# A change to a kernel

A Trainium2 kernel in Tile. Each change is traced through the code before it is run; then its result is given, and at the end why.

## The inputs

From the reference program:

~~~python
D_MODEL = 1024
BATCH = 1
SEQ = 2048
DEPTH = 2
MEM_LEN = 256
MIX_W = D_MODEL
GROUP_W = MIX_W // 4
N_FOX_HEADS = 4
N_SB_HEADS = 4
N_MLA_HEADS = 4
N_MEM_HEADS = 4
HEAD_DIM = GROUP_W // 4
MLA_Q_RANK = 256
MLA_KV_RANK = 128
MLA_NOPE = HEAD_DIM
MLA_ROPE = 32
MLA_V = GROUP_W // N_MLA_HEADS
ROPE_THETA = 10000.0
BLOCK_Q = 128
LN_EPS = 1e-5
RMS_EPS = 1e-6
FOX_FORGET_BIAS_INIT = 3.0
DEEPNORM_ALPHA = (2 * DEPTH) ** 0.25
DEEPNORM_BETA = (8 * DEPTH) ** -0.25
SPLIT_SIZES = (GROUP_W, GROUP_W, GROUP_W, N_FOX_HEADS,
               GROUP_W, GROUP_W, GROUP_W,
               MLA_Q_RANK, MLA_KV_RANK, MLA_ROPE,
               GROUP_W,
               MIX_W)
IN_COLS = sum(SPLIT_SIZES)
kernel_name = 'hybrid_fox_stickbreak_mla_memory_deepnorm'
_drawn_inputs = setup_inputs
def setup_inputs(seed: int = 0) -> dict:
    key = jax.random.key(seed)
    ks = jax.random.split(key, 18)
    f32 = jnp.float32
    nrm = lambda k, shape: jax.random.normal(k, shape, f32)
    return {
        'x': nrm(ks[0], (BATCH, SEQ, D_MODEL)),
        'mem': nrm(ks[1], (BATCH, MEM_LEN, D_MODEL)),
        'ln_in_g': 1.0 + 0.02 * nrm(ks[2], (D_MODEL,)),
        'ln_in_b': 0.02 * nrm(ks[3], (D_MODEL,)),
        'mem_ln_g': 1.0 + 0.02 * nrm(ks[4], (D_MODEL,)),
        'mem_ln_b': 0.02 * nrm(ks[5], (D_MODEL,)),
        'w_in': nrm(ks[6], (DEPTH, D_MODEL, IN_COLS)) * D_MODEL ** -0.5,
        'b_forget': FOX_FORGET_BIAS_INIT + 0.1 * nrm(ks[7], (DEPTH, N_FOX_HEADS)),
        'mla_q_norm_g': 1.0 + 0.02 * nrm(ks[8], (DEPTH, MLA_Q_RANK)),
        'w_mla_q_up': nrm(ks[9], (DEPTH, MLA_Q_RANK, N_MLA_HEADS * (MLA_NOPE + MLA_ROPE))) * MLA_Q_RANK ** -0.5,
        'mla_kv_norm_g': 1.0 + 0.02 * nrm(ks[10], (DEPTH, MLA_KV_RANK)),
        'w_mla_kv_up': nrm(ks[11], (DEPTH, MLA_KV_RANK, N_MLA_HEADS * (MLA_NOPE + MLA_V))) * MLA_KV_RANK ** -0.5,
        'w_mem_kv': nrm(ks[12], (DEPTH, D_MODEL, 2 * GROUP_W)) * D_MODEL ** -0.5,
        'w_out': nrm(ks[13], (DEPTH, MIX_W, D_MODEL)) * (MIX_W ** -0.5 * DEEPNORM_BETA),
        'ln_g': 1.0 + 0.02 * nrm(ks[14], (DEPTH, D_MODEL)),
        'ln_b': 0.02 * nrm(ks[15], (DEPTH, D_MODEL)),
    }
def setup_inputs(seed=0):
    import zlib
    import numpy as np
    out = dict(_drawn_inputs(seed))
    spreads = {}
    factors = {'mem': 3.798,
     'ln_in_g': 2.77,
     'ln_in_b': 2.906,
     'mem_ln_g': 8.0,
     'mem_ln_b': 8.0,
     'b_forget': 64.0,
     'mla_q_norm_g': 8.0,
     'w_mla_q_up': 3.846,
     'mla_kv_norm_g': 8.0,
     'w_mla_kv_up': 3.198,
     'w_mem_kv': 3.494}
    for name, (base, spread) in spreads.items():
        noise = np.random.default_rng([zlib.crc32(name.encode()), seed]).standard_normal(out[name].shape)
        drawn = base * np.exp(spread * noise) if base else spread * noise
        out[name] = __import__('jax').numpy.asarray(drawn.astype(out[name].dtype))
    for name, factor in factors.items():
        out[name] = (out[name] * factor).astype(out[name].dtype)
    return out
~~~

## The kernel

This version passes the check below.

~~~python
import math
from contextlib import ExitStack
import concourse.bass as bass
import concourse.tile as tile
from concourse import bass_isa, mybir
from concourse.masks import make_identity
from concourse._compat import with_exitstack
F16 = mybir.dt.float16
BF16 = mybir.dt.bfloat16
F32 = mybir.dt.float32
I32 = mybir.dt.int32
AF = mybir.ActivationFunctionType
ALU = mybir.AluOpType
AX = mybir.AxisListType
D = 1024
S = 2048
DEPTH = 2
MEM = 256
P = 128
KC = D // P
NT = S // P
NCH = S // 512
LN_EPS = 1e-5
RMS_EPS = 1e-6
ALPHA = (2 * DEPTH) ** 0.25
HEAD_SCALE = 0.125
MLA_SCALE = 96.0 ** -0.5
EXPM = 0x7F800000
NEG = -1.0e38
C_Q = {"fox": 0, "sb": 772, "mem": 1956}
C_K = {"fox": 256, "sb": 1028}
C_V = {"fox": 512, "sb": 1284}
C_F, C_CQ, C_KR, C_G = 768, 1540, 1924, 2212
E20 = 2.0 ** -20
NSC = 240
TOP = 2.0 ** 15
LN_TOP = 15.0 * math.log(2.0)
PLAN = [["sb0"], ["sb1", "lat"], ["fox0"], ["fox1"], ["mla0", "mem0"], ["mla1", "mem1"]]
KCOF = {"fox": 0, "sb": 2, "mla": 4, "mem": 6}
@with_exitstack
def hybrid_kernel(ctx: ExitStack, tc: tile.TileContext, x, mem, ln_in_g, ln_in_b, mem_ln_g, mem_ln_b,
                  w_in, b_forget, mla_q_norm_g, w_mla_q_up, mla_kv_norm_g, w_mla_kv_up, w_mem_kv,
                  w_out, ln_g, ln_b, cos_t, sin_t, cs_d, out):
    nc = tc.nc
    x = x[0]
    mem = mem[0]
    out = out[0]
    def pool(name, bufs, space=None):
        if space is None:
            return ctx.enter_context(tc.tile_pool(name=name, bufs=bufs))
        return ctx.enter_context(tc.tile_pool(name=name, bufs=bufs, space=space))
    cp = pool("cp", 1)
    hp = pool("hp", NCH)
    kp = pool("kp", 5)
    vp = pool("vp", 5)
    qp = pool("qp", 2)
    stp = pool("stp", 2)
    rawp = pool("rawp", 5)
    wp = pool("wp", 6)
    ptp = pool("ptp", 2)
    sbp = pool("sbp", 9)
    phl = pool("phl", 3)
    gp = pool("gp", 2)
    op = pool("op", 1)
    smp = pool("smp", 12)
    sm2 = pool("sm2", 2)
    scp = pool("scp", 1)
    ps_s = pool("ps_s", 2, bass.MemoryType.PSUM)
    ps_o = pool("ps_o", 2, bass.MemoryType.PSUM)
    ps_p = pool("ps_p", 1, bass.MemoryType.PSUM)
    ps_g = pool("ps_g", 1, bass.MemoryType.PSUM)
    dr = pool("dr", 1, bass.MemoryType.DRAM)
    V, A, G, T = nc.vector, nc.scalar, nc.gpsimd, nc.tensor
    dma = nc.sync.dma_start
    dmaT = nc.sync.dma_start_transpose
    uid = [0]
    def nm(s):
        uid[0] += 1
        return f"{s}_{uid[0]}"
    id_bf = cp.tile([P, P], BF16, name="id_bf")
    make_identity(nc, id_bf)
    id_f = cp.tile([P, P], F32, name="id_f")
    make_identity(nc, id_f)
    masks = {}
    for kind, base in (("c", 0), ("s", -1)):
        m = cp.tile([P, P], BF16, name="mask_" + kind)
        G.memset(m, 0.0)
        G.affine_select(m, m, pattern=[[-1, P]], compare_op=ALU.is_ge, fill=NEG, base=base, channel_multiplier=1)
        masks[kind] = m
    sc_all = scp.tile([P, NSC], F32, name="sc_all")
    sc_at = [0]
    def sc_tile(n=1):
        sc_at[0] += n
        assert sc_at[0] <= NSC
        return sc_all[:, sc_at[0] - n:sc_at[0]]
    def pow2(bound, n=1):
        s, u = sc_tile(n), sc_tile(n)
        V.tensor_scalar(bound, bound, 2.0 ** -90, None, op0=ALU.max)
        V.tensor_scalar(s.bitcast(I32), bound.bitcast(I32), EXPM, EXPM, op0=ALU.bitwise_and, op1=ALU.bitwise_xor)
        V.tensor_scalar(u.bitcast(I32), bound.bitcast(I32), EXPM, None, op0=ALU.bitwise_and)
        V.tensor_scalar(s, s, 2.0 ** 13, None, op0=ALU.mult)
        V.tensor_scalar(u, u, 2.0 ** -14, None, op0=ALU.mult)
        return s, u
    def absmax(dst, src):
        V.tensor_reduce(dst, src, axis=AX.X, op=ALU.max, apply_absolute_value=True)
    def allmax(m, n):
        r = smp.tile([P, 8], F32, name=nm("am"), tag="am", bufs=4)
        G.partition_all_reduce(r[:, :n], m[:, :n], P, bass_isa.ReduceOp.max)
        return r
    def split(hi, lo, src, s, eng=0):
        A.activation(hi, src, AF.Copy, scale=s)
        V.scalar_tensor_tensor(lo, src, s, hi, op0=ALU.mult, op1=ALU.subtract)
    def raw_tile():
        return rawp.tile([P, 512], F32, name=nm("raw"), tag="raw")
    def wprep(srcs):
        raws, res = [], []
        m = smp.tile([P, 8], F32, name=nm("wm"), tag="wm", bufs=4)
        for j, src in enumerate(srcs):
            for a in range(2):
                r = raw_tile()
                dma(r.rearrange("p (k n) -> p k n", n=P), src[a * 512:(a + 1) * 512].rearrange("(k p) n -> p k n", p=P))
                absmax(m[:, 2 * j + a:2 * j + a + 1], r)
                raws.append(r)
        n = len(raws)
        V.tensor_reduce(m[:, 7:8], m[:, :n], axis=AX.X, op=ALU.max)
        b = allmax(m[:, 7:8], 1)
        s, u = pow2(b[:, 0:1])
        for j in range(len(srcs)):
            w = wp.tile([P, 2, KC, P], F16, name=nm("w"), tag="w")
            for a in range(2):
                split(w[:, 0, a * 4:a * 4 + 4], w[:, 1, a * 4:a * 4 + 4],
                      raws[2 * j + a].rearrange("p (k n) -> p k n", n=P), s)
            res.append(w)
        return res, s, u
    def bound_gb(g, b, f):
        m = smp.tile([P, 8], F32, name=nm("gb"), tag="gb", bufs=4)
        absmax(m[:, 0:1], g)
        if b is None:
            V.tensor_scalar(m[:, 2:3], m[:, 0:1], f, None, op0=ALU.mult)
        else:
            absmax(m[:, 1:2], b)
            V.tensor_scalar(m[:, 2:3], m[:, 0:1], m[:, 1:2], f, op0=ALU.add, op1=ALU.mult)
        return pow2(m[:, 2:3])
    def rsqrt(v, n):
        y = smp.tile([P, 8], F32, name=nm("ry"), tag="ry", bufs=4)[:, :n]
        t = smp.tile([P, 8], F32, name=nm("rt"), tag="rt", bufs=4)[:, :n]
        V.tensor_scalar(y.bitcast(I32), v.bitcast(I32), 1, None, op0=ALU.logical_shift_right)
        V.tensor_scalar(y.bitcast(I32), y.bitcast(I32), -1.0, float(0x5F3759DF), op0=ALU.mult, op1=ALU.add)
        for _ in range(4):
            V.scalar_tensor_tensor(t, y, 0.5, y, op0=ALU.mult, op1=ALU.mult)
            V.tensor_tensor(t, t, v, op=ALU.mult)
            V.scalar_tensor_tensor(y, t, 1.5, y, op0=ALU.subtract, op1=ALU.mult)
        V.tensor_copy(v, y)
    def granule(name, shape=(P, 1024), dt=F32):
        return sbp.tile(list(shape), dt, name=nm(name), tag="sb")
    def load_gb(g, b, scaled=True):
        t = [granule("gb"), granule("gb")]
        for a, row in zip(t, (g, b)):
            dma(a, row.partition_broadcast(P))
        if not scaled:
            return t, None, None
        s, u = bound_gb(t[0], t[1], 32.0)
        for a in t:
            V.tensor_scalar(a, a, s, None, op0=ALU.mult)
        return t, s, u
    def layer_norm(xs, gb):
        n = len(xs)
        mv = smp.tile([P, 2, 4], F32, name=nm("mv"), tag="mv", bufs=4)
        for t, xt in enumerate(xs):
            st = sm2.tile([P, 2, 6], F32, name=nm("bst"), tag="bst")
            xv = xt.rearrange("p (a f) -> p a f", a=2)
            for a in range(2):
                V.bn_stats(st[:, a], xv[:, a])
            V.bn_aggr(mv[:, :, t], st)
        V.tensor_scalar(mv[:, 1, :n], mv[:, 1, :n], LN_EPS, None, op0=ALU.add)
        rsqrt(mv[:, 1, :n], n)
        for t, xt in enumerate(xs):
            V.scalar_tensor_tensor(xt, xt, mv[:, 0, t:t + 1], gb[0], op0=ALU.subtract, op1=ALU.mult)
            V.scalar_tensor_tensor(xt, xt, mv[:, 1, t:t + 1], gb[1], op0=ALU.mult, op1=ALU.add)
    def to_T(xt, dst, pool_lo):
        hi, lo, both = hl_tile(D)
        A.copy(hi, xt)
        (G if pool_lo else V).tensor_tensor(lo, xt, hi, op=ALU.subtract)
        dmaT(dst, both)
    def mm3(ps, lw, rw, first=True, last=True):
        n = len(lw)
        for k in range(n):
            (lh, ll), (rh, rl) = lw[k], rw[k]
            T.matmul(ps, lh, rh, start=(first and k == 0), stop=False)
            T.matmul(ps, lh, rl, start=False, stop=False)
            T.matmul(ps, ll, rh, start=False, stop=(last and k == n - 1))
    def stack(ps, s, dst, n=512):
        for h in range(2):
            src = ps[h * 64:(h + 1) * 64, :n]
            sh = s if isinstance(s, float) else s[h * 64:(h + 1) * 64]
            A.activation(dst[0:64, h, :n], src, AF.Copy, scale=sh)
            V.scalar_tensor_tensor(dst[64:128, h, :n], src, sh, dst[0:64, h, :n], op0=ALU.mult, op1=ALU.subtract)
    def q_stack(ps, s, dst):
        stack(ps, s, dst[:, :, 0])
        dma(dst[0:64, :, 1], dst[64:128, :, 0])
        dma(dst[64:128, :, 1], dst[0:64, :, 0])
    def wops(w):
        return [(w[:, 0, k], w[:, 1, k]) for k in range(KC)]
    memTd = dr.tile([P, 2, KC, MEM], F16, name="memTd")
    def mem_prologue():
        gb, s, u = load_gb(mem_ln_g, mem_ln_b)
        mt2 = ptp.tile([P, 2, KC, MEM], F16, name=nm("memT"), tag="pt")
        mt = [mt2[:, 0], mt2[:, 1]]
        for t in range(2):
            xt = granule("mx")
            dma(xt, mem[t * P:(t + 1) * P])
            layer_norm([xt], gb)
            to_T(xt, mt2[:, :, :, t * P:(t + 1) * P], True)
        dma(memTd, mt2)
        return s, u
    def scores(kind, h, i, b, qs, ks, qr, kr):
        n = min(1024, (i + 1) * P - 1024 * b)
        ps = ps_s.tile([P, 1024], F32, name=nm("s"), tag="s")
        subs = [(c, min(512, n - 512 * (c - 2 * b))) for c in (2 * b, 2 * b + 1) if n > 512 * (c - 2 * b)]
        j = i % 4
        npass = 3 if kind == "mla" else 2
        for v in range(npass):
            for c, m in subs:
                o = (c - 2 * b) * 512
                last = v == npass - 1 and c != i // 4
                if v < 2:
                    T.matmul(ps[:, o:o + m], qs[:, h, v, j * P:(j + 1) * P], ks[c][:, h, :m],
                             start=(v == 0), stop=last)
                else:
                    T.matmul(ps[:, o:o + m], qr[:, h, j * P:(j + 1) * P], kr[:, c * 4:c * 4 + m // P, :],
                             start=False, stop=last)
        if b == i // 8:
            o = (i - 8 * b) * P
            T.matmul(ps[:, o:o + P], id_bf, masks["s" if kind == "sb" else "c"], start=False, stop=True)
        return ps, n
    def pcol(pt, a, k, kb, j0):
        c1 = 16 + a * kb[1] + k
        if j0:
            return pt[:, c1, :]
        c0 = a * kb[0] + k
        return pt[:, c0:c1 + 1:c1 - c0, :]
    def hl_tile(n):
        t = phl.tile([P, 2048], F16, name=nm("hl"), tag="phl")
        return t[:, :n], t[:, n:2 * n], t[:, :2 * n]
    def emit_T(both, n, pt, j):
        dmaT(pt[:, 16 * j:16 * j + 2 * (n // P), :], both)
    def softmax_tile(kind, h, i, j, qs, ks, qr, kr, fb, sc, nsc, su):
        sm = smp.tile([P, 8], F32, name=nm("sm"), tag="sm", bufs=12)
        nb = i // 8 + 1
        n_all = (i + 1) * P
        at = []
        for b in range(nb):
            ps, n = scores(kind, h, i, b, qs, ks, qr, kr)
            t = granule("sb")[:, :n]
            if kind == "fox":
                V.tensor_tensor_reduce(t, ps[:, :n], fb[b][:, :n], 1.0, -3.0e38, ALU.add, ALU.max, sm[:, b:b + 1])
            else:
                V.tensor_scalar(t, ps[:, :n], 1.0, None, op0=ALU.mult, op1=ALU.max, accum_out=sm[:, b:b + 1])
            at.append(t)
        if nb == 2:
            V.tensor_tensor(sm[:, 0:1], sm[:, 0:1], sm[:, 1:2], op=ALU.max)
        V.tensor_scalar(sm[:, 2:3], sm[:, 0:1], nsc, LN_TOP, op0=ALU.mult, op1=ALU.add)
        col = h * 4 + i % 4
        for b, t in enumerate(at):
            A.activation(t, t, AF.Exp, scale=sc, bias=sm[:, 2:3], accum_out=su[:, b, col:col + 1])
        def half(b, pt):
            t = at[b]
            n = min(1024, n_all - 1024 * b)
            hi, lo, both = hl_tile(n)
            A.copy(hi, t)
            (G if j else V).tensor_tensor(lo, t, hi, op=ALU.subtract)
            emit_T(both, n, pt, j)
        return half
    def stick_tile(h, i, j, qs, ks, sc, nsc):
        carry = [None]
        def half(b, pt):
            ps, n = scores("sb", h, i, b, qs, ks, None, None)
            keep, w = granule("kp")[:, :n], granule("sg")[:, :n]
            A.activation(keep, ps[:, :n], AF.Sigmoid, scale=nsc)
            A.activation(w, ps[:, :n], AF.Sigmoid, scale=sc)
            cy = TOP if carry[0] is None else carry[0]
            V.tensor_tensor_scan(keep[:, ::-1], keep[:, ::-1], keep[:, ::-1], cy, op0=ALU.mult, op1=ALU.bypass)
            G.tensor_scalar(w[:, n - 1:n], w[:, n - 1:n], cy, 1.0, op0=ALU.mult, op1=ALU.mult)
            G.tensor_tensor(w[:, :n - 1], w[:, :n - 1], keep[:, 1:n], op=ALU.mult)
            if b:
                ct = smp.tile([P, 8], F32, name=nm("cy"), tag="cy", bufs=8)
                V.tensor_copy(ct[:, 0:1], keep[:, 0:1])
                carry[0] = ct[:, 0:1]
            hi, lo, both = hl_tile(n)
            A.copy(hi, w)
            V.tensor_tensor(lo, w, hi, op=ALU.subtract)
            emit_T(both, n, pt, j)
        return half
    def gate_sig(w, u, c, hops_c):
        ps = ps_g.tile([P, 512], F32, name=nm("pg"), tag="g")
        mm3(ps, wops(w), hops_c)
        sg = gp.tile([P, 512], F32, name=nm("sg"), tag="sg")
        A.activation(sg, ps, AF.Sigmoid, scale=u)
        V.scalar_tensor_tensor(sg, ps, 2.0 ** -50, sg, op0=ALU.mult, op1=ALU.mult)
        return sg
    def gate_tanh(w, u2, c, hops_c):
        ps = ps_g.tile([P, 512], F32, name=nm("pg"), tag="g")
        mm3(ps, wops(w), hops_c)
        sg = gp.tile([P, 512], F32, name=nm("sg"), tag="sg")
        A.activation(sg, ps, AF.Tanh, scale=u2)
        V.scalar_tensor_tensor(sg, sg, 1.0, ps, op0=ALU.add, op1=ALU.mult)
        return sg
    def norm_gate(sg, su, nb):
        if nb == 2:
            V.tensor_tensor(su[:, 0], su[:, 0], su[:, 1], op=ALU.add)
        V.reciprocal(su[:, 0], su[:, 0])
        rx = stp.tile([P, 4, 2, 64], F32, name=nm("rx"), tag="hilo")
        A.activation(rx, su[:, 0].rearrange("p (h t o) -> p t h o", h=2, o=1).broadcast_to([P, 4, 2, 64]),
                     AF.Copy, scale=2.0 ** -36)
        rb = ps_g.tile([P, 512], F32, name=nm("rb"), tag="g")
        for t in range(4):
            T.transpose(rb[:, t * P:(t + 1) * P], rx[:, t].rearrange("p h d -> p (h d)"), id_f)
        V.tensor_tensor(sg, sg, rb, op=ALU.mult)
    def half_sum(o, og, h):
        own, other = (o[h * 64:(h + 1) * 64], o[64 - h * 64:128 - h * 64])
        dst = og[h * 64:(h + 1) * 64]
        A.copy(dst, other)
        V.tensor_tensor(dst, own, dst, op=ALU.add)
    def emit_g(og, sg, dst):
        G.tensor_tensor(og, og, sg, op=ALU.mult)
        for u in range(2):
            src = og[:, u * 256:(u + 1) * 256]
            gh = op.tile([P, 2, 256], F16, name=nm("gh"), tag="gh")
            A.copy(gh[:, 0], src)
            G.tensor_tensor(gh[:, 1], src, gh[:, 0], op=ALU.subtract)
            dma(dst[:, :, u * 256:(u + 1) * 256], gh)
    def layer(l, hT, s_h, u_h, s_m, u_m, ah):
        gd = dr.tile([KC, P, 2, S], F16, name=f"gd{l}")
        fds = dr.tile([2, 2, S], F32, name=f"fds{l}")
        ctd = dr.tile([NCH, P, 3, 2, 512], F16, name=f"ctd{l}")
        krd = dr.tile([P, NT, P], F16, name=f"krd{l}")
        fd = dr.tile([4, S], F32, name=f"fd{l}")
        fld = dr.tile([4, S], F32, name=f"fld{l}")
        U_G = sc_tile(8)
        W = w_in[l]
        info = {}
        def hops(c, kcs=range(KC)):
            return [(hT[c][:, 0, k, :], hT[c][:, 1, k, :]) for k in kcs]
        def htile(c, t):
            return [(hT[c][:, 0, k, t * P:(t + 1) * P], hT[c][:, 1, k, t * P:(t + 1) * P]) for k in range(KC)]
        def S_of(s, u, s_x, u_x):
            S_, U_ = sc_tile(), sc_tile()
            V.tensor_scalar(S_, s, s_x, E20, op0=ALU.mult, op1=ALU.mult)
            V.tensor_scalar(U_, u, u_x, 2.0 ** 20, op0=ALU.mult, op1=ALU.mult)
            return S_, U_
        def latent():
            gqk = raw_tile()[:, :384]
            dma(gqk[:, 0:256], mla_q_norm_g[l].partition_broadcast(P))
            dma(gqk[:, 256:384], mla_kv_norm_g[l].partition_broadcast(P))
            s_cq, u_cq = bound_gb(gqk[:, 0:256], None, 16.0)
            s_ck, u_ck = bound_gb(gqk[:, 256:384], None, 16.0)
            V.tensor_scalar(gqk[:, 0:256], gqk[:, 0:256], s_cq, None, op0=ALU.mult)
            V.tensor_scalar(gqk[:, 256:384], gqk[:, 256:384], s_ck, None, op0=ALU.mult)
            (w1, w2), s1, u1 = wprep([W[:, C_CQ:C_CQ + P], W[:, C_CQ + P:C_CQ + 2 * P]])
            (w3,), s3, u3 = wprep([W[:, C_CQ + 2 * P:C_CQ + 3 * P]])
            rawt = raw_tile()[:, :288].rearrange("p (k n) -> p k n", n=36)
            dma(rawt[:, :, 0:32], W[:, C_KR:C_KR + 32].rearrange("(k p) n -> p k n", p=P))
            dma(rawt[:, :, 32:36], W[:, C_F:C_F + 4].rearrange("(k p) n -> p k n", p=P))
            m = smp.tile([P, 8], F32, name=nm("wm"), tag="wm", bufs=4)
            absmax(m[:, 0:1], rawt.rearrange("p k n -> p (k n)"))
            b = allmax(m, 1)
            s4, u4 = pow2(b[:, 0:1])
            w4 = kp.tile([P, 2, KC, 36], F16, name=nm("w4"), tag="k")
            split(w4[:, 0], w4[:, 1], rawt, s4)
            uu = sc_tile(2)
            V.tensor_scalar(uu[:, 0:1], u1, u_h, None, op0=ALU.mult)
            V.tensor_scalar(uu[:, 1:2], u3, u_h, None, op0=ALU.mult)
            S_kr, U_kr = S_of(s4, u4, s_h, u_h)
            u_f = sc_tile()
            V.tensor_scalar(u_f, u4, u_h, None, op0=ALU.mult)
            info["lat"] = (s_cq, u_cq, s_ck, u_ck, S_kr, U_kr)
            for c in range(NCH):
                raws = [granule("craw", (P, 2, 384)) for _ in range(2)]
                raw = [raws[t // 2][:, t % 2] for t in range(4)]
                kf = op.tile([P, 4, 36], F32, name=nm("kf"), tag="kf")
                ss = smp.tile([P, 8], F32, name=nm("ss"), tag="ss", bufs=4)
                for t in range(4):
                    ps = ps_p.tile([P, 512], F32, name=nm("pl"), tag="p")
                    ho = htile(c, t)
                    for w, o, n in ((w1, 0, 128), (w2, 128, 128), (w3, 256, 128), (w4, 384, 36)):
                        mm3(ps[:, o:o + n], ho, [(w[:, 0, k], w[:, 1, k]) for k in range(KC)])
                    A.copy(raw[t], ps[:, :384])
                    A.copy(kf[:, t], ps[:, 384:420])
                    junk = stp.tile([P, 256], F32, name=nm("junk"), tag="hilo")
                    A.activation(junk, ps[:, 0:256], AF.Square, scale=uu[:, 0:1], accum_out=ss[:, 2 * t:2 * t + 1])
                    A.activation(junk[:, :128], ps[:, 256:384], AF.Square, scale=uu[:, 1:2],
                                 accum_out=ss[:, 2 * t + 1:2 * t + 2])
                ssv = ss.rearrange("p (t a) -> p a t", a=2)
                V.tensor_scalar(ssv[:, 0], ssv[:, 0], 1.0 / 256, RMS_EPS, op0=ALU.mult, op1=ALU.add)
                V.tensor_scalar(ssv[:, 1], ssv[:, 1], 1.0 / 128, RMS_EPS, op0=ALU.mult, op1=ALU.add)
                rsqrt(ss, 8)
                V.tensor_scalar(ssv[:, 0], ssv[:, 0], uu[:, 0:1], None, op0=ALU.mult)
                V.tensor_scalar(ssv[:, 1], ssv[:, 1], uu[:, 1:2], None, op0=ALU.mult)
                cT = ptp.tile([P, 3, 2, 512], F16, name=nm("cT"), tag="pt")
                for t in range(4):
                    V.scalar_tensor_tensor(raw[t][:, 0:256], raw[t][:, 0:256], ss[:, 2 * t:2 * t + 1],
                                           gqk[:, 0:256], op0=ALU.mult, op1=ALU.mult)
                    V.scalar_tensor_tensor(raw[t][:, 256:384], raw[t][:, 256:384], ss[:, 2 * t + 1:2 * t + 2],
                                           gqk[:, 256:384], op0=ALU.mult, op1=ALU.mult)
                    hl = phl.tile([P, 3, 2, P], F16, name=nm("chl"), tag="phl")
                    rv = raw[t].rearrange("p (b n) -> p b n", b=3)
                    A.copy(hl[:, :, 0], rv)
                    V.tensor_tensor(hl[:, :, 1], rv, hl[:, :, 0], op=ALU.subtract)
                    dmaT(cT.rearrange("p b a s -> p (b a) s")[:, :, t * P:(t + 1) * P],
                         hl.rearrange("p b a n -> p (b a n)"))
                dma(ctd[c], cT)
                kt = phl.tile([P, 4, P], F16, name=nm("krt"), tag="phl")
                x1, x2 = kf[:, :, 0:16], kf[:, :, 16:32]
                cst = op.tile([P, 2, 4, 16], F32, name=nm("cst"), tag="gh")
                dma(cst[:, 0], cos_t[:, 4 * c:4 * c + 4])
                dma(cst[:, 1], sin_t[:, 4 * c:4 * c + 4])
                cb, sb_ = cst[:, 0], cst[:, 1]
                rt = stp.tile([P, 4, 4, 16], F32, name=nm("rrt"), tag="hilo")
                V.tensor_tensor(rt[:, :, 0], x1, cb, op=ALU.mult)
                V.tensor_tensor(rt[:, :, 1], x2, sb_, op=ALU.mult)
                V.tensor_tensor(rt[:, :, 2], x1, sb_, op=ALU.mult)
                V.tensor_tensor(rt[:, :, 3], x2, cb, op=ALU.mult)
                V.tensor_tensor(rt[:, :, 0], rt[:, :, 0], rt[:, :, 1], op=ALU.subtract)
                V.tensor_tensor(rt[:, :, 1], rt[:, :, 2], rt[:, :, 3], op=ALU.add)
                rr = rt[:, :, 0:2].rearrange("p t a d -> p t (a d)")
                A.activation(kt[:, :, 0:32], rr, AF.Copy, scale=E20)
                V.scalar_tensor_tensor(kt[:, :, 64:96], rr, E20, kt[:, :, 0:32], op0=ALU.mult, op1=ALU.subtract)
                V.tensor_copy(kt[:, :, 32:64], kt[:, :, 0:32])
                V.tensor_copy(kt[:, :, 96:128], kt[:, :, 64:96])
                krT = phl.tile([P, 4, P], F16, name=nm("krT"), tag="phl")
                dmaT(krT, kt.rearrange("p t d -> p (t d)"))
                dma(krd[:, 4 * c:4 * c + 4], krT)
                pf = ps_p.tile([P, 512], F32, name=nm("pf"), tag="p")
                for t in range(4):
                    T.transpose(pf[0:4, t * P:(t + 1) * P], kf[:, t, 32:36], id_f)
                fl = stp.tile([4, 512], F32, name=nm("fl"), tag="hilo")
                A.activation(fl, pf[0:4], AF.Copy, scale=u_f[0:4])
                dma(fld[:, c * 512:(c + 1) * 512], fl)
                yield
        def mla_up(p):
            s_cq, u_cq, s_ck, u_ck, S_kr, U_kr = info["lat"]
            rq = raw_tile()[:, :384].rearrange("p (k h d) -> p k h d", k=2, h=2)
            dma(rq.rearrange("p k h d -> p k (h d)"),
                w_mla_q_up[l][:, p * 192:(p + 1) * 192].rearrange("(k p) n -> p k n", p=P))
            rk = raw_tile()[:, :256].rearrange("p (h t d) -> p h t d", h=2, t=2)
            dma(rk.rearrange("p h t d -> p (h t d)"), w_mla_kv_up[l][:, p * 256:(p + 1) * 256])
            m = smp.tile([P, 8], F32, name=nm("wm"), tag="wm", bufs=4)
            absmax(m[:, 0:1], rq.rearrange("p k h d -> p (k h d)"))
            absmax(m[:, 1:2], rk.rearrange("p h t d -> p (h t d)"))
            b = allmax(m, 2)
            ss, us = pow2(b[:, 0:2], 2)
            w = wp.tile([P, 2048], F16, name=nm("w"), tag="w")
            wq = w[:, 0:1024].rearrange("p (a k n) -> p a k n", a=2, k=2)
            wk = w[:, 1024:1536].rearrange("p (a t n) -> p a t n", a=2, t=2)
            for lo, hi, at, d in ((0, 64, 0, 64), (64, 96, 128, 32), (80, 96, 192, 32), (64, 80, 208, 32)):
                n = hi - lo
                for k in range(2):
                    o = at - 192 if at >= 192 else 0
                    base = min(at, 192)
                    dst = [wq[:, a, k, base:base + 2 * d].rearrange("p (h d) -> p h d", h=2)[:, :, o:o + n] for a in range(2)]
                    split(dst[0], dst[1], rq[:, k, :, lo:hi], ss[:, 0:1])
            for t in range(2):
                dst = [wk[:, a, t].rearrange("p (h d) -> p h d", h=2) for a in range(2)]
                split(dst[0], dst[1], rk[:, :, t], ss[:, 1:2])
            S_q, U_q = S_of(ss[:, 0:1], us[:, 0:1], s_cq, u_cq)
            S_k, U_k = S_of(ss[:, 1:2], us[:, 1:2], s_ck, u_ck)
            a_n, a_r, sc, nsc = (sc_tile() for _ in range(4))
            V.tensor_scalar(a_n, S_kr, U_k, 1.0, op0=ALU.mult, op1=ALU.min)
            V.tensor_scalar(a_n, a_n, E20, None, op0=ALU.mult)
            V.tensor_scalar(a_r, S_k, U_kr, 1.0, op0=ALU.mult, op1=ALU.min)
            V.tensor_scalar(a_r, a_r, E20, None, op0=ALU.mult)
            V.tensor_tensor(sc, U_k, U_kr, op=ALU.max)
            V.tensor_scalar(sc, sc, U_q, MLA_SCALE, op0=ALU.mult, op1=ALU.mult)
            return wq, wk, a_n, a_r, sc, nsc, U_k
        def mla_chunk(c, wq, wk, a_n, a_r, qs):
            cT = []
            for b in range(3):
                t = raw_tile().bitcast(F16).rearrange("p (a s) -> p a s", a=2)
                dma(t, ctd[c, :, b])
                cT.append((t[:, 0], t[:, 1]))
            ps = ps_p.tile([P, 512], F32, name=nm("pk"), tag="p")
            mm3(ps, [(wk[:, 0, 0], wk[:, 1, 0])], cT[2:])
            kst = kp.tile([P, 2, 512], F16, name=nm("k"), tag="k")
            stack(ps, E20, kst)
            ps = ps_p.tile([P, 512], F32, name=nm("pq"), tag="p")
            mm3(ps, [(wq[:, 0, k, 0:128], wq[:, 1, k, 0:128]) for k in range(2)], cT[:2])
            q_stack(ps, a_n, qs)
            cs = raw_tile()
            dma(cs, cs_d[:, c * 512:(c + 1) * 512])
            ps = ps_p.tile([P, 512], F32, name=nm("pr"), tag="p")
            mm3(ps, [(wq[:, 0, k, 128:256], wq[:, 1, k, 128:256]) for k in range(2)], cT[:2])
            V.tensor_tensor(cs, ps, cs, op=ALU.mult)
            rr = stp.tile([64, 512], F32, name=nm("rr"), tag="hilo")
            V.tensor_tensor(rr, cs[0:64], cs[64:128], op=ALU.add)
            qr = wp.tile([P, 2, 512], F16, name=nm("qr"), tag="w")
            for h in range(2):
                src = rr[h * 32:(h + 1) * 32]
                A.activation(qr[0:32, h], src, AF.Copy, scale=a_r[h * 32:(h + 1) * 32])
                V.scalar_tensor_tensor(qr[32:64, h], src, a_r[h * 32:(h + 1) * 32], qr[0:32, h],
                                       op0=ALU.mult, op1=ALU.subtract)
            dma(qr[64:128], qr[0:64])
            ps = ps_p.tile([P, 512], F32, name=nm("pv"), tag="p")
            for t in range(4):
                mm3(ps[:, t * P:(t + 1) * P], [tuple(x[:, t * P:(t + 1) * P] for x in cT[2])],
                    [(wk[:, 0, 1], wk[:, 1, 1])])
            return kst, qr, v_evac(ps)
        def v_evac(ps):
            vt = vp.tile([P, 4, 2, P], F16, name=nm("v"), tag="v")
            src = ps.rearrange("p (a d) -> p a d", d=64)
            dv = vt.rearrange("p t h d -> p (t h) d")
            A.activation(dv[:, :, 0:64], src, AF.Copy, scale=E20)
            V.scalar_tensor_tensor(dv[:, :, 64:128], src, E20, dv[:, :, 0:64], op0=ALU.mult, op1=ALU.subtract)
            return vt
        def forget():
            f_all = ptp.tile([4, S], F32, name=nm("fall"), tag="pt")
            dma(f_all, fld)
            bf = scp.tile([4, 1], F32, name=nm("bf"), tag=nm("bf"))
            dma(bf, b_forget[l].rearrange("(h o) -> h o", o=1))
            A.activation(f_all, f_all, AF.Identity, bias=bf)
            t = ptp.tile([4, S], F32, name=nm("ft"), tag="pt")
            A.activation(t, f_all, AF.Abs)
            A.activation(t, t, AF.Exp, scale=-1.0)
            A.activation(t, t, AF.Ln, bias=1.0)
            V.scalar_tensor_tensor(f_all, f_all, 0.0, t, op0=ALU.min, op1=ALU.subtract)
            V.tensor_tensor_scan(f_all, f_all, f_all, 0.0, op0=ALU.add, op1=ALU.bypass)
            dma(fd, f_all)
        U_V = [None] * KC
        u_g8 = sc_tile(8)
        def gate_w(kc):
            (w,), s, u = wprep([W[:, C_G + kc * P:C_G + (kc + 1) * P]])
            V.tensor_scalar(u_g8[:, kc:kc + 1], u, u_h, None, op0=ALU.mult)
            u2 = sc_tile()
            V.tensor_scalar(u2, u_g8[:, kc:kc + 1], 0.5, None, op0=ALU.mult)
            return w, u2
        def pair(kind, p):
            kc = KCOF[kind] + p
            ks, vs = [], []
            kr = None
            if kind == "mla":
                wq, wk, a_n, a_r, sc, nsc, U_v = mla_up(p)
                kr = granule("kr", (P, NT, P), F16)
                dma(kr, krd)
            else:
                (wq,), sq, uq = wprep([W[:, C_Q[kind] + p * P:C_Q[kind] + (p + 1) * P]])
                S_q, U_q = S_of(sq, uq, s_h, u_h)
                if kind == "mem":
                    (wk,), sk, uk = wprep([w_mem_kv[l][:, p * P:(p + 1) * P]])
                    (wv,), sv, uv = wprep([w_mem_kv[l][:, 256 + p * P:256 + (p + 1) * P]])
                    sx, ux = s_m, u_m
                else:
                    (wk,), sk, uk = wprep([W[:, C_K[kind] + p * P:C_K[kind] + (p + 1) * P]])
                    (wv,), sv, uv = wprep([W[:, C_V[kind] + p * P:C_V[kind] + (p + 1) * P]])
                    sx, ux = s_h, u_h
                S_k, U_k = S_of(sk, uk, sx, ux)
                S_v, U_v = S_of(sv, uv, sx, ux)
                sc, nsc = sc_tile(), sc_tile()
                V.tensor_scalar(sc, U_q, U_k, HEAD_SCALE, op0=ALU.mult, op1=ALU.mult)
            V.tensor_scalar(nsc, sc, -1.0, None, op0=ALU.mult)
            U_V[kc] = U_v
            if kind == "fox":
                isc = sc_tile()
                V.tensor_scalar(isc, S_q, S_k, -8.0, op0=ALU.mult, op1=ALU.mult)
                if p == 0:
                    forget()
                f2 = stp.tile([32, P], F32, name=nm("f2"), tag="hilo")
                dma(f2, fd[2 * p:2 * p + 2, :].rearrange("h (r n) -> (h r) n", n=P))
                V.tensor_scalar(f2, f2, isc[0:32], None, op0=ALU.mult)
                dma(fds[p].rearrange("h (r n) -> (h r) n", n=P), f2)
            if kind == "mem":
                mT2 = ptp.tile([P, 2, KC, MEM], F16, name=nm("memT"), tag="pt")
                dma(mT2, memTd)
                mT = [mT2[:, 0], mT2[:, 1]]
                mo = [(mT[0][:, k], mT[1][:, k]) for k in range(KC)]
                ps = ps_p.tile([P, 512], F32, name=nm("pk"), tag="p")
                mm3(ps[:, :MEM], wops(wk), mo)
                km = kp.tile([P, 2, 512], F16, name=nm("k"), tag="k")
                stack(ps, E20, km, MEM)
                vm = vp.tile([P, 4, 2, P], F16, name=nm("v"), tag="v")
                ps = ps_p.tile([P, 512], F32, name=nm("pv"), tag="p")
                for t in range(2):
                    mm3(ps[:, t * P:(t + 1) * P], [(a[:, t * P:(t + 1) * P], b[:, t * P:(t + 1) * P]) for a, b in mo], wops(wv))
                src = ps[:, :256].rearrange("p (a d) -> p a d", d=64)
                dv = vm.rearrange("p t h d -> p (t h) d")[:, 0:4]
                A.activation(dv[:, :, 0:64], src, AF.Copy, scale=E20)
                V.scalar_tensor_tensor(dv[:, :, 64:128], src, E20, dv[:, :, 0:64], op0=ALU.mult, op1=ALU.subtract)
            wg, u2 = gate_w(kc)
            for c in range(NCH):
                qs = qp.tile([P, 2, 2, 512], F16, name=nm("q"), tag="q")
                qr = None
                if kind == "mla":
                    kst, qr, vt = mla_chunk(c, wq, wk, a_n, a_r, qs)
                    ks.append(kst)
                    vs.append(vt)
                else:
                    if kind != "mem":
                        ps = ps_p.tile([P, 512], F32, name=nm("pk"), tag="p")
                        mm3(ps, wops(wk), hops(c))
                        kst = kp.tile([P, 2, 512], F16, name=nm("k"), tag="k")
                        stack(ps, E20, kst)
                        ks.append(kst)
                    ps = ps_p.tile([P, 512], F32, name=nm("pq"), tag="p")
                    mm3(ps, wops(wq), hops(c))
                    q_stack(ps, E20, qs)
                    if kind != "mem":
                        ps = ps_p.tile([P, 512], F32, name=nm("pv"), tag="p")
                        for t in range(4):
                            mm3(ps[:, t * P:(t + 1) * P], htile(c, t), wops(wv))
                        vs.append(v_evac(ps))
                if kind == "sb":
                    sg = gate_sig(wg, u_g8[:, kc:kc + 1], c, hops(c))
                else:
                    sg = gate_tanh(wg, u2, c, hops(c))
                og = op.tile([P, 512], F32, name=nm("og"), tag="og")
                if kind != "sb":
                    su = smp.tile([P, 2, 8], F32, name=nm("su"), tag="su", bufs=4)
                for h in range(2):
                    o = ps_o.tile([P, 512], F32, name=nm("o"), tag="o")
                    if kind == "mem":
                        ps = ps_s.tile([P, 1024], F32, name=nm("s"), tag="s")
                        for j in range(4):
                            for v in range(2):
                                T.matmul(ps[:, j * 256:(j + 1) * 256], qs[:, h, v, j * P:(j + 1) * P], km[:, h, :MEM],
                                         start=(v == 0), stop=(v == 1))
                        psv = ps.rearrange("p (j k) -> p j k", j=4)
                        sm = sm2.tile([P, 8], F32, name=nm("smm"), tag="smm")
                        V.tensor_reduce(sm[:, 0:4], psv, axis=AX.X, op=ALU.max)
                        V.tensor_scalar(sm[:, 4:8], sm[:, 0:4], nsc, LN_TOP, op0=ALU.mult, op1=ALU.add)
                        pe = granule("pe", (P, 4, MEM))
                        for j in range(4):
                            A.activation(pe[:, j], psv[:, j], AF.Exp, scale=sc, bias=sm[:, 4 + j:5 + j],
                                         accum_out=su[:, 0, h * 4 + j:h * 4 + j + 1])
                        hl = phl.tile([P, 2, 4, MEM], F16, name=nm("hl"), tag="phl")
                        A.copy(hl[:, 0], pe)
                        (G if h else V).tensor_tensor(hl[:, 1], pe, hl[:, 0], op=ALU.subtract)
                        pt = ptp.tile([P, 2, 4, 2, P], F16, name=nm("pt"), tag="pt")
                        dmaT(pt.rearrange("p a j k q -> p (a j k) q"), hl.rearrange("p a j n -> p (a j n)"))
                        for n, (a, k) in enumerate(((0, 0), (1, 0), (1, 1), (0, 1))):
                            r0, r1 = (64 * k, 64 * k + 64) if a else (0, 128)
                            T.matmul(o[r0:r1], vm[:, k, h, 0:r1 - r0], pt[:, a, :, k, :], start=(n == 0), stop=(n == 3))
                        half_sum(o, og, h)
                        continue
                    fb = []
                    if kind == "fox":
                        for b in range(c // 2 + 1):
                            n = min(1024, (c + 1) * 512 - 1024 * b)
                            f = granule("fb")
                            dma(f[:, :n], fds[p, h:h + 1, b * 1024:b * 1024 + n].partition_broadcast(P))
                            fb.append(f)
                    for g in (2 * c, 2 * c + 1):
                        nb = (2 * g + 1) // 8 + 1
                        halves = []
                        for j in range(2):
                            i = 2 * g + j
                            if kind == "sb":
                                halves.append(stick_tile(h, i, j, qs, ks, sc, nsc))
                            else:
                                halves.append(softmax_tile(kind, h, i, j, qs, ks, qr, kr, fb, sc, nsc, su))
                        nk = 2 * g + 2
                        oc = (g % 2) * 256
                        bs = list(range(nb - 1, -1, -1)) if kind == "sb" else list(range(nb))
                        seq = []
                        for b in bs:
                            kk = range(8 * b, min(nk, 8 * b + 8))
                            seq.append([(1, k) for k in kk] + [(0, k) for k in kk])
                        full = (0, 8 * bs[0])
                        seq[0].remove(full)
                        seq[0].insert(0, full)
                        total, n = sum(len(q) for q in seq), 0
                        for b, sq in zip(bs, seq):
                            pt = ptp.tile([P, 32, P], F16, name=nm("pt"), tag="pt")
                            kb = [min(8, 2 * g + 1 + j - 8 * b) for j in range(2)]
                            for f in halves:
                                f(b, pt)
                            for a, k in sq:
                                j0 = 0 if k <= 2 * g else 1
                                r0, r1 = (64 * (k % 2), 64 * (k % 2) + 64) if a else (0, 128)
                                n += 1
                                T.matmul(o[r0:r1, oc + j0 * P:oc + 256], vs[k // 4][:, k % 4, h, 0:r1 - r0],
                                         pcol(pt, a, k % 8, kb, j0),
                                         start=(n == 1), stop=(n == total))
                    half_sum(o, og, h)
                if kind != "sb":
                    norm_gate(sg, su, 2 if kind != "mem" and c >= 2 else 1)
                emit_g(og, sg, gd[kc, :, :, c * 512:(c + 1) * 512])
                yield
        for group in PLAN:
            gens = [latent() if g == "lat" else pair(g[:-1], int(g[-1])) for g in group]
            for _ in range(NCH):
                for g in gens:
                    next(g)
        for kc in range(KC):
            V.tensor_scalar(U_G[:, kc:kc + 1], U_V[kc], u_g8[:, kc:kc + 1], 2.0 ** 35, op0=ALU.mult, op1=ALU.mult)
        last = l == DEPTH - 1
        s_n = u_n = None
        if last:
            gb = load_gb(ln_g[l], ln_b[l], False)[0]
        else:
            o_at, sc_at[0] = sc_at[0], 16
            gb, s_n, u_n = load_gb(ln_g[l], ln_b[l])
            al = alpha_of(u_n)
            assert sc_at[0] <= 32
            sc_at[0] = o_at
        mx = smp.tile([P, 2, 8], F32, name=nm("wmx"), tag="wmx", bufs=1)
        for k in range(KC):
            for a in range(2):
                r = raw_tile()
                dma(r, w_out[l][k * P:(k + 1) * P, a * 512:(a + 1) * 512])
                absmax(mx[:, a, k:k + 1], r)
        V.tensor_tensor(mx[:, 0], mx[:, 0], mx[:, 1], op=ALU.max)
        V.tensor_tensor(mx[:, 0], mx[:, 0], U_G, op=ALU.mult)
        V.tensor_reduce(mx[:, 1, 0:1], mx[:, 0], axis=AX.X, op=ALU.max)
        b = allmax(mx[:, 1], 1)
        s_o, u_o = pow2(b[:, 0:1])
        fk = sc_tile(8)
        V.tensor_scalar(fk, U_G, s_o, None, op0=ALU.mult)
        wo = []
        for k in range(KC):
            if k < 4:
                if k % 2 == 0:
                    w2 = ptp.tile([P, 2, 2, D], F16, name=nm("wo"), tag="pt")
                w = w2[:, k % 2]
            else:
                w = granule("wo", (P, 2, D), F16)
            for a in range(2):
                r = raw_tile()
                dma(r, w_out[l][k * P:(k + 1) * P, a * 512:(a + 1) * 512])
                split(w[:, 0, a * 512:(a + 1) * 512], w[:, 1, a * 512:(a + 1) * 512], r, fk[:, k:k + 1])
            wo.append(w)
        hTn = None
        ahn = None
        if not last:
            hTn = [None] * NCH
            ahn = dr.tile([S, D], F32, name=f"ah{l + 1}")
        def load_gc(c2):
            gc = [wp.tile([P, KC, 256], F16, name=nm("gc"), tag="w") for _ in range(2)]
            for a in range(2):
                dma(gc[a], gd[:, :, a, c2 * 256:(c2 + 1) * 256].rearrange("k p t -> p k t"))
            return gc
        gcs = load_gc(0)
        for c2 in range(NT // 2):
            gc, ys = gcs, []
            for t in range(2):
                ts_ = slice((2 * c2 + t) * P, (2 * c2 + t + 1) * P)
                yt = granule("yt")
                dma(yt, ah[ts_, :])
                ps = ps_s.tile([P, 1024], F32, name=nm("y"), tag="s")
                for k in range(KC):
                    for a, b2 in ((0, 0), (0, 1), (1, 0)):
                        for n in range(2):
                            T.matmul(ps[:, n * 512:(n + 1) * 512], gc[a][:, k, t * P:(t + 1) * P],
                                     wo[k][:, b2, n * 512:(n + 1) * 512],
                                     start=(k == 0 and a == 0 and b2 == 0), stop=(k == KC - 1 and a == 1))
                V.scalar_tensor_tensor(yt, ps, u_o, yt, op0=ALU.mult, op1=ALU.add)
                ys.append(yt)
            if c2 + 1 < NT // 2:
                gcs = load_gc(c2 + 1)
            layer_norm(ys, gb)
            for t in range(2):
                tt = 2 * c2 + t
                if last:
                    dma(out[tt * P:(tt + 1) * P, :], ys[t])
                else:
                    finish_h(ys[t], tt, al, hTn, ahn, pool_lo=True)
        if last:
            return None
        return hTn, s_n, u_n, ahn
    def alpha_of(u):
        al = sc_tile()
        V.tensor_scalar(al, u, ALPHA, None, op0=ALU.mult)
        return al
    def finish_h(yt, tt, al, hTn, ahn, pool_lo=False):
        c, j = tt // 4, tt % 4
        if j == 0:
            hTn[c] = hp.tile([P, 2, KC, 512], F16, name=nm("hT"), tag="hT")
        to_T(yt, hTn[c][:, :, :, j * P:(j + 1) * P], pool_lo)
        A.activation(yt, yt, AF.Copy, scale=al)
        dma(ahn[tt * P:(tt + 1) * P, :], yt)
    gb, s_h, u_h = load_gb(ln_in_g, ln_in_b)
    al = alpha_of(u_h)
    hT = [None] * NCH
    ah = dr.tile([S, D], F32, name="ah0")
    for t2 in range(NT // 2):
        xs = [granule("xt") for _ in range(2)]
        for t in range(2):
            dma(xs[t], x[(2 * t2 + t) * P:(2 * t2 + t + 1) * P, :])
        layer_norm(xs, gb)
        for t in range(2):
            finish_h(xs[t], 2 * t2 + t, al, hT, ah, pool_lo=True)
    s_m, u_m = mem_prologue()
    for l in range(DEPTH):
        sc_at[0] = 32
        r = layer(l, hT, s_h, u_h, s_m, u_m, ah)
        if r is not None:
            hT, s_h, u_h, ah = r
_INS = ['x', 'mem', 'ln_in_g', 'ln_in_b', 'mem_ln_g', 'mem_ln_b', 'w_in', 'b_forget', 'mla_q_norm_g',
        'w_mla_q_up', 'mla_kv_norm_g', 'w_mla_kv_up', 'w_mem_kv', 'w_out', 'ln_g', 'ln_b']
_OUTS = [((1, 2048, 1024), 'float32')]
def _rope_tables():
    import numpy as np
    half = 16
    inv = (10000.0 ** (-np.arange(half) / half)).astype(np.float32)
    ang = np.arange(S, dtype=np.float32)[:, None] * inv[None, :]
    cos = np.cos(ang.astype(np.float64)).astype(np.float32)
    sin = np.sin(ang.astype(np.float64)).astype(np.float32)
    tok = lambda a: np.ascontiguousarray(a.reshape(NT, P, half).transpose(1, 0, 2))
    c2 = np.concatenate([cos, cos], axis=1).T
    s2 = np.concatenate([-sin, sin], axis=1).T
    return tok(cos), tok(sin), np.ascontiguousarray(np.concatenate([c2, c2, s2, s2], axis=0))
def kernel(**inputs):
    import numpy as _np
    import concourse.bacc as _bacc
    import concourse.tile as _tile
    from concourse import mybir as _mybir
    from concourse.bass_utils import run_bass_kernel_spmd as _run
    nc = _bacc.Bacc("TRN2", target_bir_lowering=False, num_devices=1)
    arrays, args = {}, []
    named = [(f"in_{n}_dram", _np.ascontiguousarray(inputs[n])) for n in _INS]
    named += list(zip(("cos_t", "sin_t", "cs_d"), _rope_tables()))
    for name, a in named:
        arrays[name] = a
        args.append(nc.dram_tensor(name, a.shape, _mybir.dt.from_np(a.dtype), kind="ExternalInput").ap())
    for i, (shape, dtype) in enumerate(_OUTS):
        dt = _mybir.dt.from_np(_np.dtype(dtype))
        args.append(nc.dram_tensor(f"out_{i}_dram", shape, dt, kind="ExternalOutput").ap())
    with _tile.TileContext(nc, schedule_with_timeline_sim=True) as tc:
        hybrid_kernel(tc, *args)
    r = _run(nc, [arrays], core_ids=[0])
    got = tuple(r.results[0][f"out_{i}_dram"] for i in range(len(_OUTS)))
    return got[0]
~~~

## The check

Each version is built for the chip and then run in the instruction-level simulator with its race detector on. The run must end, and the outputs must be finite and agree with the reference within bounds. A version can fail by a data race, a semaphore race, a deadlock, NaN or inf, wrong values, a read of memory that it has not written, or a refusal by the build. The simulator fills memory that was never written with NaN and refuses most reads of bytes that still belong to an earlier tile. Tile gives a tile its slot at its first write; tiles of one tag take their slots in the order in which the code first writes them, while other ready work may be reordered; a deadlock over slots is found when the kernel is built. The race detector takes semaphore waits and drains, with what follows from them, as order. Queue order serves between TensorE's matmuls and transposes, except in the row-tile case below; on another engine it does not order a compute instruction's write after an earlier compute instruction's read, whatever the distance. It also counts as data races, when nothing orders them, two engines on one PSUM bank and 32-partition quadrant, reads included; two matmuls from different row tiles of one tiling mode into one bank and quadrant; and two Pool instructions in which different Q7 cores both read or both write the same 16 partitions, the cores being counted from each operand's start partition. A wait on an engine's compute instruction covers its earlier compute instructions. Most reads of SBUF or PSUM bytes last written under another tensor's name are refused, padding included.

## Change 1, to the kernel above

~~~diff
--- before.py
+++ after.py
@@ -67,8 +67,7 @@
     scp = pool("scp", 1)
     ps_s = pool("ps_s", 2, bass.MemoryType.PSUM)
     ps_o = pool("ps_o", 2, bass.MemoryType.PSUM)
-    ps_p = pool("ps_p", 1, bass.MemoryType.PSUM)
-    ps_g = pool("ps_g", 1, bass.MemoryType.PSUM)
+    ps_p = pool("ps_p", 2, bass.MemoryType.PSUM)
     dr = pool("dr", 1, bass.MemoryType.DRAM)
     V, A, G, T = nc.vector, nc.scalar, nc.gpsimd, nc.tensor
     dma = nc.sync.dma_start
@@ -292,14 +291,14 @@
             emit_T(both, n, pt, j)
         return half
     def gate_sig(w, u, c, hops_c):
-        ps = ps_g.tile([P, 512], F32, name=nm("pg"), tag="g")
+        ps = ps_p.tile([P, 512], F32, name=nm("pg"), tag="p")
         mm3(ps, wops(w), hops_c)
         sg = gp.tile([P, 512], F32, name=nm("sg"), tag="sg")
         A.activation(sg, ps, AF.Sigmoid, scale=u)
         V.scalar_tensor_tensor(sg, ps, 2.0 ** -50, sg, op0=ALU.mult, op1=ALU.mult)
         return sg
     def gate_tanh(w, u2, c, hops_c):
-        ps = ps_g.tile([P, 512], F32, name=nm("pg"), tag="g")
+        ps = ps_p.tile([P, 512], F32, name=nm("pg"), tag="p")
         mm3(ps, wops(w), hops_c)
         sg = gp.tile([P, 512], F32, name=nm("sg"), tag="sg")
         A.activation(sg, ps, AF.Tanh, scale=u2)
@@ -312,7 +311,7 @@
         rx = stp.tile([P, 4, 2, 64], F32, name=nm("rx"), tag="hilo")
         A.activation(rx, su[:, 0].rearrange("p (h t o) -> p t h o", h=2, o=1).broadcast_to([P, 4, 2, 64]),
                      AF.Copy, scale=2.0 ** -36)
-        rb = ps_g.tile([P, 512], F32, name=nm("rb"), tag="g")
+        rb = ps_p.tile([P, 512], F32, name=nm("rb"), tag="p")
         for t in range(4):
             T.transpose(rb[:, t * P:(t + 1) * P], rx[:, t].rearrange("p h d -> p (h d)"), id_f)
         V.tensor_tensor(sg, sg, rb, op=ALU.mult)
~~~

### Trace

1. The diff, hunk by hunk.
- Hunk 1: pool `ps_g` (1 buf, tag "g") is removed; `ps_p` goes from 1 to 2 bufs, tag "p".
- Hunk 2: the `pg` tile of `gate_sig` and of `gate_tanh`, [128, 512] fp32, moves to `ps_p`, tag "p".
- Hunk 3: `rb` in `norm_gate`, [128, 512] fp32, moves to `ps_p`, tag "p".
No instruction is added or removed; there are no hand-written semaphores.

2. PSUM space. The Trainium skill, "PSUM — Partial Sum Buffer", gives 8 banks of 2 KiB per partition. `ps_s`: 2 × 4096 B = 8192. `ps_o`: 2 × 2048 = 4096. `ps_p`: 2 × 2048 = 4096. Total 16384 B, 8 banks exactly. Before: 8192 + 4096 + 2048 + 2048, the same. All tag "p" tiles (`pl`, `pf`, `pk`, `pq`, `pr`, `pv`, `pg`, `rb`) are [P, 512] F32, one bank each. `ps_g` is named on four lines only, all four in the diff.

3. Slot order of tag "p", by first write.
- sb0, chunk 0: pk, pq, pv, pg; no `rb`.
- Group sb1 + lat, per chunk: pk, pq, pv, pg, then pl × 4, pf.
- fox0, chunk c: pk, pq, pv, pg, rb, then pk of c+1.
- Group mla0 + mem0, chunk 0: pk, pq, pr, pv, pg, rb; then mem setup pk, pv; then pq, pg, rb. Chunks 1 to 3: pk, pq, pr, pv, pg, rb, pq, pg, rb.

4. Can a "p" tile be held across later "p" tiles that its readers need? Last readers:
- pk: `stack(ps, E20, kst)`, directly after `mm3`.
- pq: `stack` inside `q_stack`; the two DMAs read SBUF only.
- pr: `V.tensor_tensor(cs, ps, cs, op=ALU.mult)`.
- pv: the two ops of `v_evac`, and for the mem setup the same two ops written inline.
- pg: `V.scalar_tensor_tensor(sg, ps, 2.0 ** -50, sg, ...)` or `V.scalar_tensor_tensor(sg, sg, 1.0, ps, ...)`; the function returns `sg`, an SBUF tile.
- rb: `V.tensor_tensor(sg, sg, rb, op=ALU.mult)`.
- pl, pf: the ScalarE copies and Squares, then `fl`.
Every one is read to the end before the code names the next "p" tile. No tile crosses a `yield`.

5. Does the new ordering close a cycle? `rb` of chunk c needs `su`, so all the scores and Exps of chunk c. Now pk(c+1) cannot be first written before rb(c). Attention of chunk c reads `qs`, `ks[0..c]`, `vs[0..c]`, all from earlier "p" tiles; nothing of chunk c+1. Last trip, fox c=3: pk, pq, pv, pg, rb, then fox1's pk(0). The cost is lost overlap.

6. Readers that wait on SBUF slots while holding a bank. pg's Activation needs a `gp` "sg" slot (2 bufs), freed by `emit_g` two chunks back in code order. pk needs a `kp` slot (5 bufs): mla ks[0..3] plus `km` is 5; in sb1 + lat, four plus `w4` is 5. mla1's first `kst` needs a slot freed by the last mla0 or mem0 reads, earlier in the code. pr's reader needs the `raw` tile `cs`, unchanged. Each new edge (slot release, tag order) runs from earlier code to later code, and the plain program order needs one "p" slot at a time. No cycle follows.

7. Accumulation bits. `pg` may land in a bank last written by transposes (`rb`, `pf`) or by grouped matmuls (pv, pl). Does it add onto stale data? `start=(first and k == 0)` on the first matmul covers 128 partitions × 512 columns and overwrites. For pv, each t group starts, runs all its k and stops before t+1 starts, and matmuls run in program order; a later start clears bits, not data, of finished columns. The mem pk writes `ps[:, :MEM]` with start set.

8. Transposes into a bank last used by matmuls. `rb[:, t * P:(t + 1) * P]`, t = 0..3, fp32, fill columns 0 to 511 on 128 partitions. The flag that `T.transpose` sets is not in the printed lines. Stale set bits would matter only without a first flag; `rb` following `pg` in one bank and `pf` following `pl` already met fully set bits on every trip, so the shared tag creates no stale set bits that `rb` had not already met.

9. Unwritten reads. `pg` and `rb` are fully written under their own name before reading. Partial tiles read only what they write: pl columns 0 to 419, `pf[0:4]`, mem pk `:n` = 256, mem pv `ps[:, :256]`.

10. Bank conflicts. Two live tiles occupy different banks. On slot reuse the first matmul waits for the release, which depends on all ScalarE and VectorE readers. Inside `pg` the VectorE read depends on the ScalarE result through `sg`. All matmuls into "p" contract over 128 partitions, so no two row tiles share a bank. Each VectorE op keeps one PSUM tensor input.

11. Weighing. Space is exact, bits are reset, and no read is uncovered. The riskiest new access is a TensorE write of pk(c+1) or `pg` into the bank just held by `rb` or pv; it is closed by the release after `V.tensor_tensor(sg, sg, rb, op=ALU.mult)` or after the two ops of `v_evac`, and by `start=(first and k == 0)`. A slot deadlock from the scheduler's choices is the remaining small risk. The version is expected to pass.

Verdict before the run: it passes the check (chance of passing: 90 in 100).

### Result

The version deadlocked.

~~~text
DeadlockException: Deadlock detected!
Tile w_484_3155 (needed by I-3156, InstActivation from kernel.py::110) is waiting for a slot of tag 'w' of pool 'wp' (bufs=6); all of that tag's slots are held by w_404_2659, w_409_2681, w_414_2701, w_419_2727, w_478_3130, w_479_3135.
Tile raw_830_6725 (needed by I-6726, InstDMACopy from kernel.py::120) is waiting for a slot of tag 'raw' of pool 'rawp' (bufs=5); all of that tag's slots are held by raw_469_3088, raw_481_3141, raw_482_3144, raw_825_6703, raw_826_6706.
Tile pl_497_3388 (needed by I-3389, InstMatmult from kernel.py::188) is waiting for a slot of tag 'p' of pool 'ps_p' (bufs=2); all of that tag's slots are held by pl_493_3184, pl_495_3286.
If the tiles on a line above must be live at the same time, raise bufs= for their tag or give some of them another tag.
  line 824, in kernel: with _tile.TileContext(nc, schedule_with_timeline_sim=True) as tc:
~~~

## Trying a fix

In group `["sb1", "lat"]`, `w_404` to `w_419` are sb1's four weights, `w_478` and `w_479` are `w1` and `w2`: six slots. `w3` (`w_484`) is a seventh. `pl_493` and `pl_495` need it, `pl_497` queues behind them, and sb1's later chunks queue behind `pl_497`. `raw_830` belongs to fox0's preparation, a consequence. Before, `pg` for chunks 1 to 3 ran ahead in `ps_g`: two `sg` slots serve chunks 1 and 2, and chunk 3's matmuls need none, so `wg` (`w_419`) came free for `w3`. Hunk 2 puts `pg` behind the `pl` tiles. The repair tried here supplies a seventh 4096-byte tile. A seventh `wp` buffer exceeds the roughly 2 KiB left in SBUF; tag "sb" has nine such slots and this group needs few.

~~~diff
--- before.py
+++ after.py
@@ -112,5 +112,5 @@
     def raw_tile():
         return rawp.tile([P, 512], F32, name=nm("raw"), tag="raw")
-    def wprep(srcs):
+    def wprep(srcs, mk=None):
         raws, res = [], []
         m = smp.tile([P, 8], F32, name=nm("wm"), tag="wm", bufs=4)
@@ -126,5 +126,5 @@
         s, u = pow2(b[:, 0:1])
         for j in range(len(srcs)):
-            w = wp.tile([P, 2, KC, P], F16, name=nm("w"), tag="w")
+            w = wp.tile([P, 2, KC, P], F16, name=nm("w"), tag="w") if mk is None else mk()
             for a in range(2):
                 split(w[:, 0, a * 4:a * 4 + 4], w[:, 1, a * 4:a * 4 + 4],
@@ -357,5 +357,6 @@
             V.tensor_scalar(gqk[:, 256:384], gqk[:, 256:384], s_ck, None, op0=ALU.mult)
             (w1, w2), s1, u1 = wprep([W[:, C_CQ:C_CQ + P], W[:, C_CQ + P:C_CQ + 2 * P]])
-            (w3,), s3, u3 = wprep([W[:, C_CQ + 2 * P:C_CQ + 3 * P]])
+            (w3,), s3, u3 = wprep([W[:, C_CQ + 2 * P:C_CQ + 3 * P]],
+                                  lambda: granule("w3", (P, 2, KC, P), F16))
             rawt = raw_tile()[:, :288].rearrange("p (k n) -> p k n", n=36)
             dma(rawt[:, :, 0:32], W[:, C_KR:C_KR + 32].rearrange("(k p) n -> p k n", p=P))
~~~

Tag "w" then holds 4 + 2 = 6 tiles in this group, so code order needs no early release. `w3` fills exactly one 4096-byte "sb" slot; with two `craw` or two stick tiles that is three of nine. SBUF and PSUM totals stay the same. Mla with mem peaks at five "w" tiles, since `qr` of a chunk is read out before mem's weights, and mem's `wk` and `wv` before its `wg`. The new risk is another tag that also relied on early `pg` matmuls; counting finds none. Chance of passing: 90 in 100.

The patched version passed the check.

The run confirms that `w3` in an "sb" slot ends the deadlock with the shared two-slot tag "p" kept; it does not show the earlier run-ahead of `pg`, which is read from the code, and the patched version was not run on a chip. The patch cures the fault: a seventh tile gets a seventh place. It gives up one of nine "sb" slots while `latent()` runs. No other place needs mending.

## Why change 1 failed

The deciding rule is Tile's, stated with the check: tiles of one tag are first written in the order in which the code writes them. A separate tag "g" had protected these lines before the change, because its order holds no `pl` tile. With `pg` in tag "p", every chunk-3 reader of sb1's weights comes after latent chunk 0.

On a chip. The build stops while the instructions are being ordered, so no program exists and nothing reaches a chip.

The trace in hindsight. Step 6 went wrong: "Each new edge (slot release, tag order) runs from earlier code to later code, and the plain program order needs one "p" slot at a time. No cycle follows." It assumed that plain code order is feasible for every tag. It counted `gp`, `kp` and `raw` but never "w", so it missed that a slot wait already pointed at later code, which a forward tag edge can close into a cycle. The patched version makes that assumption hold for "w" in this group.

Step 3 printed the order "pk, pq, pv, pg, then pl × 4", but step 5 tested only `rb`. Step 4 listed the readers of `pl`, not the weights its writers need. Step 6 also said that an "sg" slot is freed by `emit_g` two chunks back; where mla and mem interleave, both pairs draw on the two slots and it is one chunk back. That played no part here.

Step 8 is also false that `pf` after `pl` met "fully set bits": `pl` ends with a start on `w4`'s group, leaving only columns 384 to 419 set. That played no part here. Step 11 is false in calling a slot deadlock a small risk from the scheduler's choices: the cycle follows from the six "w" slots and the order of tag "p".

To carry over. When tiles move into a shared tag in a kernel with interleaved generators, count the tiles live in code order for every other tag against its `bufs`. Where the count exceeds `bufs`, find the run-ahead that frees the slot and check that the merged tag order still allows it.
